# A change to a kernel

A Trainium2 kernel in raw Bass. Each change is traced through the code before it is run; then its result is given, and at the end why.

## The inputs

From the reference program:

~~~python
D_MODEL = 1024
BATCH = 1
SEQ = 128
DEPTH = 1
DEC_BATCH = 1
DEC_SEQ = 1024
PAST_LEN = 256
GRID_W = 64
EPS = 1e-6
HG_HEADS = 4
HG_DK = 128
HG_DV = 128
HG_KW = HG_HEADS * HG_DK
HG_VW = HG_HEADS * HG_DV
HG_CHUNK = 32
LRU_W = D_MODEL // 2
LRU_BLOCKS = 8
LRU_BW = LRU_W // LRU_BLOCKS
CONV_W = 4
LRU_C = 8.0
PK_HEADS = 8
N_KEYS = 128
N_EXPERTS = N_KEYS * N_KEYS
PK_TOPK = 16
PK_DQ = 256
PK_DH = PK_DQ // 2
PK_TOKEN_BLOCK = 128
IN_SIZES = (HG_KW, HG_KW, HG_KW, HG_VW, HG_VW, LRU_W, LRU_W, D_MODEL, D_MODEL)
IN_W = sum(IN_SIZES)
IN_SPLITS = tuple(sum(IN_SIZES[:i + 1]) for i in range(len(IN_SIZES) - 1))
kernel_name = 'hybrid_hgrn2_rglru_peer_diffusion_step'
_drawn_inputs = setup_inputs
def setup_inputs(seed: int = 0) -> dict:
    key = jax.random.key(seed)
    ks = jax.random.split(key, 32)
    D = D_MODEL
    def nrm(k, shape, s):
        return jax.random.normal(k, shape, jnp.float32) * s
    a_c = jax.random.uniform(ks[18], (DEPTH, 2, LRU_W), jnp.float32, 0.9, 0.999)
    sig = a_c ** (1.0 / LRU_C)
    lru_lambda = jnp.log(sig) - jnp.log1p(-sig)
    return {
        'x_prompt': nrm(ks[0], (BATCH, SEQ, D), 1.0),
        'x_sample': nrm(ks[1], (DEC_BATCH, DEC_SEQ, D), 1.0),
        'state_hgrn': nrm(ks[2], (DEC_BATCH, DEPTH, 2, HG_HEADS, HG_DK, HG_DV), 0.5),
        'state_rglru': nrm(ks[3], (DEC_BATCH, DEPTH, 2, LRU_W), 0.5),
        'c': nrm(ks[4], (DEC_BATCH, D), 1.0),
        'c_ctx': nrm(ks[5], (D,), 1.0),
        'w_mod': nrm(ks[6], (DEPTH, D, 6 * D), 0.5 * D ** -0.5),
        'b_mod': nrm(ks[7], (DEPTH, 6 * D), 0.01),
        'norm1': 1.0 + nrm(ks[8], (DEPTH, D), 0.02),
        'w_in': nrm(ks[9], (DEPTH, D, IN_W), D ** -0.5),
        'hg_lb_logits': nrm(ks[10], (2, DEPTH + 1, HG_KW), 0.5),
        'hg_norm': 1.0 + nrm(ks[11], (DEPTH, HG_DV), 0.02),
        'lru_conv_w': nrm(ks[12], (DEPTH, CONV_W, LRU_W), CONV_W ** -0.5),
        'lru_conv_b': nrm(ks[13], (DEPTH, LRU_W), 0.01),
        'lru_w_r': nrm(ks[14], (DEPTH, 2, LRU_BLOCKS, LRU_BW, LRU_BW), LRU_BW ** -0.5),
        'lru_b_r': nrm(ks[15], (DEPTH, 2, LRU_W), 0.01),
        'lru_w_i': nrm(ks[16], (DEPTH, 2, LRU_BLOCKS, LRU_BW, LRU_BW), LRU_BW ** -0.5),
        'lru_b_i': nrm(ks[17], (DEPTH, 2, LRU_W), 0.01),
        'lru_lambda': lru_lambda,
        'w_branch_a': nrm(ks[19], (DEPTH, HG_VW, D), HG_VW ** -0.5),
        'w_branch_b': nrm(ks[20], (DEPTH, LRU_W, D), LRU_W ** -0.5),
        'w_out': nrm(ks[21], (DEPTH, D, D), D ** -0.5),
        'norm2': 1.0 + nrm(ks[22], (DEPTH, D), 0.02),
        'pk_w_q': nrm(ks[23], (DEPTH, D, PK_HEADS * PK_DQ), D ** -0.5),
        'pk_sub_keys': nrm(ks[24], (DEPTH, 2, PK_HEADS, N_KEYS, PK_DH), PK_DH ** -0.5),
        'pk_u': nrm(ks[25], (DEPTH, N_EXPERTS, D), D ** -0.5),
        'pk_v': nrm(ks[26], (DEPTH, N_EXPERTS, D), PK_HEADS ** -0.5),
        'norm_f': 1.0 + nrm(ks[27], (D,), 0.02),
    }
def setup_inputs(seed=0):
    import zlib
    import numpy as np
    out = dict(_drawn_inputs(seed))
    spreads = {}
    factors = {'state_hgrn': 25.897,
     'state_rglru': 3.644,
     'norm1': 3.446,
     'hg_norm': 8.0,
     'lru_b_r': 41.112,
     'lru_b_i': 31.492,
     'norm2': 23.061,
     'norm_f': 9.453,
     'lru_conv_b': 4.316}
    for name, (base, spread) in spreads.items():
        noise = np.random.default_rng([zlib.crc32(name.encode()), seed]).standard_normal(out[name].shape)
        drawn = base * np.exp(spread * noise) if base else spread * noise
        out[name] = __import__('jax').numpy.asarray(drawn.astype(out[name].dtype))
    for name, factor in factors.items():
        out[name] = (out[name] * factor).astype(out[name].dtype)
    return out
~~~

## The kernel

This version passes the check below. Parts that the changes do not touch are left out, as marked.

~~~python
from contextlib import ExitStack
import numpy as np
import concourse.bass as bass
from concourse import mybir
ALU = mybir.AluOpType
ACT = mybir.ActivationFunctionType
F32 = mybir.dt.float32
I32 = mybir.dt.int32
U32 = mybir.dt.uint32
AX_X = mybir.AxisListType.X
P = 128
D = 1024
KD = D // P
N_CTX = 128
N_LAT = 1024
T = N_CTX + N_LAT
TILES = T // P
NCH = 3
CH = T // NCH
# ... lines 20 to 22 left out
HEADS = 4
CHUNK = 32
# ... lines 25 to 29 left out
MOD1 = 2 * D // 512
# ... lines 31 to 41 left out
HALF = P // 2
EARLY = 3
TA = EARLY * P
PIECE = 2 * P
# ... lines 46 to 53 left out
A_HB = A_OA + HEADS * T
A_W = A_HB + HEADS * T
A_BUF = A_W + NB * D
XR_W = T + 8
A_S = A_BUF + 17 * T + XR_W
NS = 12
A_ATT = A_S + NS * P
A_KET = A_ATT + 4 * P
A_SM = A_KET + 4 * P
A_WRI = A_SM + T + CHUNK
# ... lines 64 to 66 left out
A_MG = A_BUF
A_WM = A_W
WM = 24 * P
A_SIG = A_MG + KD * T
A_WO = A_END - KD * D
A_MOD = A_SIG + 4 * CH
A_SMALL = A_MOD + 6 * D
assert A_MOD + KD * 512 + 4 * 512 == A_SMALL and A_SMALL + 512 <= A_WO
assert A_WM + 2 * WM <= A_BUF and TA + 3 * PIECE == T
WM_STRIPS = 8
assert WM == WM_STRIPS * TA
A_KEY = 16 * D
A_XB = KD * D
assert A_XB + 4 * D <= A_KEY and A_KEY + 16 * P <= A_W and 9 * D <= KD * T
# ... lines 81 to 103 left out
def build(nc, xT, x_tok, cT, w_mod, b_mod, n1T, w_in, par, wri, s0, w_mg, w_out, n2, nf, w_q, keys,
          uv, y_out, hg_out, lru_out, mod_d, x1_d):
    ctx = ExitStack()
    sb = lambda name, shape, dt=F32: nc.alloc_sbuf_tensor(name, shape, dt)
    sem = lambda name: nc.alloc_semaphore(name)
    AR = sb("arena", [P, A_END])
    ident = sb("ident", [P, P])
# ... lines 111 to 116 left out
    sh1 = sb("sh1", [P, KD, 2])
    w1 = sb("w1", [P, KD, 2])
    eps = sb("eps", [P, 1])
    pick = sb("pick", [P, 2, 2])
    pr = sb("pr", [P, HEADS, NPAR])
    ps_ = sb("ps_", [P, HEADS, 40])
# ... lines 123 to 125 left out
    PS = nc.alloc_psum_tensor("ps", [P, 8, 512], F32)
    hT = AR[:, A_HT:A_OA].rearrange("p (k t) -> p k t", k=KD)
    oA = AR[:, A_OA:A_HB].rearrange("p (k t) -> p k t", k=HEADS)
    hB = AR[:, A_HB:A_W].rearrange("p (k t) -> p k t", k=HEADS)
    W = AR[:, A_W:A_BUF].rearrange("p (b k c) -> p b k c", b=NB, k=KD)
    buf = lambda n: AR[:, A_BUF + n * T:A_BUF + (n + 1) * T]
    Q, SG, K, CUM = buf(0), [buf(1), buf(2)], [buf(3), buf(4)], buf(5)
    QD, KI, KE = [buf(6), buf(7)], [buf(8), buf(9)], [buf(10), buf(11)]
    V, XC, R, I = buf(12), buf(13), [buf(14), buf(15)], [buf(16), AR[:, A_BUF + 17 * T + 0:A_BUF + 17 * T + 0 + T]]
    XR = AR[:, A_BUF + 17 * T:A_BUF + 17 * T + XR_W]
    S = AR[:, A_S:A_ATT].rearrange("p (n v) -> p n v", n=NS)
    ATT = AR[:, A_ATT:A_KET].rearrange("p (d n t) -> p d n t", d=2, n=2)
    KET = AR[:, A_KET:A_SM].rearrange("p (n k) -> p n k", n=2)
    SM = AR[:, A_SM:A_WRI]
    WRI = AR[:, A_WRI:A_S0].rearrange("p (g c) -> p g c", g=4)
    S0 = AR[:, A_S0:A_SF].rearrange("p (d v) -> p d v", d=2)
    SF = AR[:, A_SF:A_SF + 2 * P].rearrange("p (d v) -> p d v", d=2)
    WMOD = AR[:, A_BUF:A_BUF + MOD1 * 4096].rearrange("p (n k c) -> p n k c", n=MOD1, k=KD)
    a_mrow = A_BUF + MOD1 * 4096
    MROW, BROW = AR[:, a_mrow:a_mrow + 2 * D], AR[0:2, a_mrow + 2 * D:a_mrow + 4 * D]
# ... lines 146 to 156 stand in the diff
    MACC = [[AR[:, A_MOD + 4096 + 4 * 512:A_MOD + 4096 + 5 * 512], WMOD2[u][:, 0]] for u in range(2)]
    BROW2 = [AR[0:2, A_MOD + 4096 + n * 512:A_MOD + 4096 + (n + 1) * 512] for n in range(2, 4)]
    Vt = V.rearrange("p (t v) -> p t v", t=TILES)
    ROOT = [CUM, SG[1]]
    s_c, s_ms = sem("consts_ready"), sem("consts_step")
    l_x, l_c, l_b, s_silu = [sem(f"l_x{n}") for n in range(KD // 2)], sem("l_c"), sem("l_b"), sem("silu_ready")
    l_mw, l_mw2 = [sem(f"l_mw{c}") for c in range(MOD1)], [sem(f"l_mw_late{u}") for u in range(2)]
    m_ready, m_evac, s_dv = sem("mod_ready"), sem("mod_evac"), sem("dve_chain")
    tanh_w = sem("tanh_written")
    t_ready, w1_ready = sem("modT_ready"), sem("w1_ready")
# ... lines 167 to 195 left out
    def z_of(h, b, n):
        return PS[:, (h * ZC + b * NCH + n) % 2, 0:CH]
    def turned(n):
        return PS[:, (3, 6, 7)[n], 0:CH]
    def share(j):
        return PS[:, 3 + j, 0:P]
    OUT = PS[:, 7, 0:P]
# ... lines 203 to 227 left out
    WMG = [AR[:, A_WM + n * WM:A_WM + (n + 1) * WM].rearrange("p (b c) -> p b c", c=P) for n in range(2)]
    SIG = [[AR[:, A_SIG + (2 * n + g) * CH:A_SIG + (2 * n + g + 1) * CH] for g in range(2)] for n in range(2)]
    WOA = AR[:, A_WO:A_WO + KD * D].rearrange("p (k c) -> p k c", k=KD)
    bw = lambda n: AR[:, A_W + n * D:A_W + (n + 1) * D]
    MIXT = [bw(3), bw(3), bw(4)]
    H2A = [bw(6), bw(3), bw(4)]
    bm = lambda n: AR[:, A_MOD + n * D:A_MOD + (n + 1) * D]
    N2A, W2A, SH2A = bm(0), [bm(1), bm(3), bm(3)], [bm(2), bm(4), bm(4)]
    XA, G1A = [bw(0), bm(5), bw(2)], [bw(4), bw(5), bw(5)]
    strips = AR[:, 0:A_W].rearrange("p (s t) -> p s t", s=16)
    WMB_IN = [strips[:, u * WM_STRIPS:(u + 1) * WM_STRIPS, 0:TA] for u in range(2)]
    WMB = lambda u, w: strips[:, u * WM_STRIPS + w // 3, (w % 3) * P:(w % 3 + 1) * P]
# ... lines 240 to 246 left out
    YA, ZA = MG[:, :, 0:P], MG[:, :, P:2 * P]
    WOB = AR[:, 0:KD * D].rearrange("p (k c) -> p k c", k=KD)
    xb = lambda n: AR[:, A_XB + n * D:A_XB + (n + 1) * D]
    XB, MIXB, G1B = [xb(0), xb(1)], xb(2), xb(3)
# ... lines 251 to 265 stand in the diff
    small = [A_SMALL]
    def sm(*shape, dt=F32):
        n = int(np.prod(shape))
        ap = AR[:, small[0]:small[0] + n]
        small[0] += n
        assert small[0] <= A_WO
# ... lines 272 to 276 left out
    st, warm = sm(8), orms[:, 0:1]
# ... lines 278 to 298 left out
    h2_st, l_h2, st_sc, l_sc = sem("h2_stored"), sem("l_h2"), [sem("score_st0"), sem("score_st1")], sem("l_scores")
    l_g2, l_nf = sem("l_g2"), sem("l_nf")
    l_xn, l_xe, l_y = sem("l_xn"), sem("l_xe"), sem("l_sum")
    n_sq, n_sd, h2_r, h2t_r, h2t_e = sem("n_square"), sem("n_sd"), sem("h2_ready"), sem("h2T_ready"), sem("h2T_evac")
# ... lines 303 to 310 left out
    e_sq, e_sd, y_r, y_st = (sem(x) for x in ("end_square", "end_sd", "y_ready", "y_stored"))
    it_r, hv_r = sem("iota_ready"), sem("half_identities_ready")
    PAIR_STEPS, FRONT_STEPS, END_STEPS = 16, 2, 4
    END_ORDER = (2, 1, 3, 0, 4, 5, 6, 7, 8)
# ... lines 315 to 339 left out
    def stage_b_sp(sp, ends_out):
        def mod_weights(j, ks=slice(0, KD)):
            sp.dma_start(WMOD2[j % 2][:, ks], w_mod[j + MOD1][:, ks]).then_inc(l_mw2[j % 2], 16)
        def mod_bias(j):
            u = j % 2
            sp.dma_start(BROW2[u], b_mod[:, (j + MOD1) * 512:(j + MOD1 + 1) * 512]).then_inc(l_mw2[u], 16)
        for ks in (slice(1, KD), slice(0, 1)):
            mod_weights(0, ks)
        ends_out(HEADS - 1)
        mod_bias(0)
        sp.wait_ge(hg_done, HEADS * NCH)
# ... lines 351 to 353 left out
        sp.wait_ge(st_out, 48 * HEADS)
        sp.dma_start(WOA, w_out).then_inc(l_wo, 16)
        for j in range(KD):
            u = j % 2
            if j + 2 < KD:
# ... lines 359 to 362 left out
                sp.wait_ge(m_ready, j + 1 + MOD1)
# ... lines 364 to 366 left out
            sp.wait_ge(m_evac, j + 1 + MOD1)
            sp.dma_start(mod_d[:, (j + MOD1) * 512:(j + MOD1 + 1) * 512], MROW2[u]).then_inc(md_out[u], 16)
# ... lines 369 to 386 left out
        sp.wait_ge(m_evac, MODC)
# ... lines 388 to 396 left out
        for t in range(1, EARLY):
            sp.wait_ge(x1_r, t + 1)
            sp.dma_start(x1_d[t], XA[t]).then_inc(x1_a[t], 16)
        sp.wait_ge(h2_r, EARLY)
        sp.dma_start(h2_d, H2A[2]).then_inc(h2_st, 16)
        staged = [n for n, (i, t) in enumerate(QUERY_ORDER) if t]
        def score_in(t, i):
            u = staged.index(query_number(i, t))
            sp.wait_ge(c_pair, (t * PAIRS + i - 1) * PAIR_STEPS + 2)
            sp.wait_ge(st_sc[u % 2], 16 * (u // 2 + 1))
# ... lines 407 to 428 left out
        sp.dma_start(H2[0], h2_d).then_inc(l_h2, 16)
# ... lines 430 to 445 left out
        for t in range(EARLY, TILES):
# ... lines 447 to 450 left out
            sp.dma_start(x1_d[t], XB[t % 2]).then_inc(x1_a[t % 2], 16)
            if t + 2 < TILES:
                sp.wait_ge(x1_a[t % 2], 16 * ((t - EARLY) // 2 + 2))
                sp.dma_start(XB[t % 2], x_tok[t + 2]).then_inc(l_xa[t % 2], 16)
# ... lines 455 to 483 stand in the diff
                finished(1)
            elif t == EARLY + 1:
# ... lines 486 to 491 stand in the diff
    def stage_b_pool(pool):
        pool.wait_ge(m_ready, MODC)
        nc.gpsimd.iota(iota, pattern=[[1, TOPK]], base=0, channel_multiplier=0,
                       allow_small_or_imprecise_dtypes=True).then_inc(it_r, 1)
        for t in range(TILES):
            for s in range(SLOTS):
# ... lines 498 to 502 left out
                elif n == 5:
                    pool.wait_ge(h2_r, EARLY)
# ... lines 505 to 515 left out
    def stage_b_pe(pe, finish_heads):
        SOURCES = ((hT, 0, KD), (hT, KD, KD), (oA, 2 * KD, HEADS), (hB, 2 * KD + HEADS, HEADS))
        def merge_early(j, sources=range(4)):
# ... lines 519 to 523 left out
            for g in sources:
# ... lines 525 to 527 left out
                if j == 0 and g == 0:
                    pe.wait_ge(s_r, HEADS * NSU)
                    pe.wait_ge(o_a, HEADS * TI)
                if j == 0 and g == 2:
                    pe.wait_ge(hg_done, HEADS * NCH)
                    pe.wait_ge(lru_done, HEADS + 1)
                if j == 1 and g == 0:
                    pe.wait_ge(z_free, HEADS * ZC)
                if g == 3 and j:
                    pe.wait_ge(m_evac, MOD1 + j)
                for k in range(nk):
                    mm = nc.tensor.matmul(PS[:, 4 * (1 - u) + g, 0:TA], WMG[u][:, w0 + k, :], act_in[:, k, 0:TA],
# ... lines 540 to 542 left out
            mm.then_inc(mg_ready, 1)
        def mod_block(j):
# ... lines 545 to 548 left out
            for c in range(2):
                mm = nc.tensor.matmul(PS[0:2, 4 * u + 3, :], pick[:, c, :], MACC[u][c],
                                      start=(c == 0), stop=(c == 1))
            mm.then_inc(m_ready, 1)
        def mix(t, n, ks=range(KD)):
            wo, bank = (WOA, 2 * (t % 2) + n) if t < EARLY else (WOB, 4 + 2 * (1 - t % 2) + n)
            if n == 0 and ks[0] == 0:
                if t == 0:
                    pe.wait_ge(l_wo, 16)
                    pe.wait_ge(mg_free, KD)
                    pe.wait_ge(m_evac, MODC - 1)
# ... lines 560 to 564 left out
            for k in ks:
                mm = nc.tensor.matmul(PS[:, bank, :], MG[:, k, t * P:(t + 1) * P], wo[:, k, n * 512:(n + 1) * 512],
                                      start=(k == 0), stop=(k == KD - 1))
            if n == 1 and ks[-1] == KD - 1:
                mm.then_inc(mix_r, 1)
        def front(t):
            pe.wait_ge(h2_r, t + 1)
            rows, banks = (H2A[t], (6, 7)) if t < EARLY else (H2[t % 2], (4, 7))
            if t == 0:
                pe.wait_ge(m_evac, MODC)
# ... lines 575 to 581 left out
            for k in range(KD):
                mm = nc.tensor.transpose(PS[:, banks[k // 4], (k % 4) * P:(k % 4 + 1) * P],
                                         rows[:, k * P:(k + 1) * P], ident[:])
            mm.then_inc(h2t_r, 1)
        def queries_early(n, half):
# ... lines 587 to 593 left out
            for c in range(2):
                for k in range(KD):
                    mm = nc.tensor.matmul(PS[:, 4, half * PIECE + c * P:half * PIECE + (c + 1) * P],
                                          WQP[buf][:, k, c], H2TA[t][:, k, :],
                                          start=(k == 0), stop=(k == KD - 1))
            if half == 1:
                mm.then_inc(q_r, 1)
        def queries(t, i, c):
# ... lines 602 to 607 left out
            for k in range(KD):
                mm = nc.tensor.matmul(PS[:, 4, c * P:(c + 1) * P], WQ[:, k, (i * 4 + c) * P:(i * 4 + c + 1) * P],
                                      H2T[:, k, :], start=(k == 0), stop=(k == KD - 1))
            if c == 3:
                mm.then_inc(q_r, 1)
        def score(n, i):
# ... lines 614 to 621 left out
            for c in range(4):
                key = KEYA(i * 4 + c) if n < PAIRS * EARLY else KEYS[:, (i * 4 + c) * P:(i * 4 + c + 1) * P]
                mm = nc.tensor.matmul(PS[:, 6, c * P:(c + 1) * P], QTS[:, c * P:(c + 1) * P], key,
                                      start=True, stop=True)
            mm.then_inc(sc_r, 1)
        def merge_late(n):
# ... lines 628 to 632 left out
            for g, (act_in, w0, nk) in enumerate(SOURCES):
# ... lines 634 to 640 left out
                mm = nc.tensor.matmul(PS[:, 4 + g, 0:CH], WMB(j % 2, m), act_in[:, k, sl],
                                      start=(k == 0), stop=(k == nk - 1))
            if m == 2 * KD - 1:
                mm.then_inc(mg_gates, 1)
            elif m == 23:
                mm.then_inc(mg_ready, 1)
        def products(t, g):
# ... lines 648 to 654 left out
            for n in range(2):
                for turned in range(GRP):
                    s = (n0 + turned) % RING
                    for r in range(2):
                        rows = slice(r * HALF, (r + 1) * HALF)
                        c = (r + turned) % 2
                        mm = nc.tensor.matmul(PS[c * HALF:(c + 1) * HALF, 2 * r + n, :], DG[rows, s, :],
                                              RG[s][rows, D + n * 512:D + (n + 1) * 512],
                                              start=(g == 0), stop=(g == GROUPS - 1))
            mm.then_inc(v_used, GRP)
# ... lines 665 to 708 left out
    def stage_b_act(act):
        A = nc.scalar.activation
        for j in range(KD):
            act.wait_ge(mg_ready, j + 1)
            for g in range(2):
                ins = A(SIG[j % 2][g], PS[:, 4 * (1 - j % 2) + g, 0:TA], ACT.Sigmoid)
            ins.then_inc(mg_sig, 1)
        A(warm, eps[:], ACT.Sqrt)
        def row_norm(t):
            if t < EARLY:
                act.wait_ge(x1_r, t + 1)
# ... lines 720 to 726 stand in the diff
        def rows_out(t):
            act.wait_ge(h2t_r, t + 1)
            banks = (6, 7) if t < EARLY else (4, 7)
            to = H2TA[t] if t < EARLY else H2T
            for n in range(2):
                cp = A(to[:, 4 * n:4 * n + 4, :], PS[:, banks[n], :].rearrange("p (k c) -> p k c", c=P), ACT.Copy)
            cp.then_inc(h2t_e, 1)
        def queries_out(n):
# ... lines 735 to 737 left out
            A(QTS, PS[:, 4, :], ACT.Copy).then_inc(q_e, 1)
        staged = [n for n, (i, t) in enumerate(QUERY_ORDER) if t]
        def scores_out(n):
            act.wait_ge(sc_r, n + 1)
            to = SCS
            if n in staged:
                u = staged.index(n)
                to = STG[u % 2]
                if u >= 2:
                    act.wait_ge(st_sc[u % 2], 16 * (u // 2))
# ... lines 748 to 756 left out
            A(to, PS[:, 6, :], ACT.Copy).then_inc(sc_e, 1)
            if n in staged:
                i, t = QUERY_ORDER[n]
                act.wait_ge(sc_e, n + 1)
                act.dma_start(sc_d[t, i], to).then_inc(st_sc[u % 2], 16)
        def gates(t, i):
            act.wait_ge(top_r, t * PAIRS + i + 1)
            A(BEST, BEST, ACT.Exp).then_inc(ge_r, 1)
        def merge_late(c):
# ... lines 766 to 773 stand in the diff
                ins = A(SIG[c % 2][g], PS[:, 4 + g, 0:CH], ACT.Sigmoid)
            ins.then_inc(mg_sig, 1)
        def turned_sums(t):
            act.wait_ge(v_used, (t + 1) * SLOTS)
# ... lines 778 to 781 left out
            else:
                z = in_strips(ZB)
                if t == 2:
                    act.wait_ge(c_rows, 1)
                else:
                    act.wait_ge(y_r, END_ORDER.index(t))
            for r in range(2):
                to, fro = slice(r * HALF, (r + 1) * HALF), slice((1 - r) * HALF, (2 - r) * HALF)
                A(z[to], PS[fro, 2 * r:2 * r + 2, :].rearrange("p b (x c) -> p (b x) c", c=P), ACT.Copy)\
                    .then_inc(acc_free, 1)
        def end(k):
            act.wait_ge(e_sq, k + 1)
            A(st[:, 3:4], st[:, 2:3], ACT.Sqrt, bias=eps[:], scale=1.0 / D).then_inc(e_sd, 1)
        row_norm(0)
        act.dma_start(x1_d[0], XA[0]).then_inc(x1_a[0], 16)
        for r in range(2):
            rows = slice(r * HALF, (r + 1) * HALF)
            A(halves[rows], ident[rows, rows], ACT.Copy).then_inc(hv_r, 1)
# ... lines 800 to 813 left out
        b, after = Between(), Between()
# ... lines 815 to 831 left out
        for k, t in enumerate(END_ORDER[:-1]):
# ... lines 833 to 843 left out
    def stage_b_dve(dve):
        v = nc.vector
        def mod_sums(j, ks=range(KD)):
            u = j % 2
            dve.wait_ge(l_mw2[u], 48 * (j // 2 + 1))
            for k in ks:
                if k:
                    dve.wait_ge(m_sum, j * KD + k)
                elif j:
                    dve.wait_ge(m_ready, MOD1 + j)
                for c in range(2):
# ... lines 855 to 859 left out
                    else:
                        ins = v.scalar_tensor_tensor(out=MACC[u][c], in0=WMOD2[u][:, k], scalar=cs[:, k, c:c + 1],
                                                     in1=MACC[u][c], op0=ALU.mult, op1=ALU.add)
                ins.then_inc(m_sum, 1)
        def merged(n, bank, j, sl, width):
            sig = SIG[n % 2]
            for g in range(2):
                ins = v.tensor_tensor(sig[g][:, 0:width], PS[:, bank + g, 0:width], sig[g][:, 0:width], ALU.mult)
            ins.then_inc(mg_ch, 1)
            dve.wait_ge(mg_ch, n + 1)
            v.tensor_tensor(MG[:, j, sl], sig[0][:, 0:width], sig[1][:, 0:width], ALU.add).then_inc(mg_free, 1)
        dve.wait_ge(hg_done, HEADS * NCH)
        for j in range(KD):
# ... lines 873 to 878 left out
            dve.wait_ge(m_ready, MOD1 + j + 1)
            if j >= 2:
                dve.wait_ge(md_out[u], 16 * (j // 2))
            v.tensor_tensor(MROW2[u], PS[0:2, 4 * u + 3, :], BROW2[u], ALU.add).then_inc(m_evac, 1)
# ... lines 883 to 887 left out
        def x1(t):
# ... lines 889 to 899 left out
            v.tensor_tensor(o, PS[:, bank:bank + 2, :].rearrange("p b c -> p (b c)"), g1, ALU.mult).then_inc(mix_f, 1)
            dve.wait_ge(mix_f, t + 1)
            v.tensor_tensor(x, o, x, ALU.add).then_inc(x1_r, 1)
        def rows_ready(w2, n2_):
            v.scalar_tensor_tensor(out=w2, in0=w2, scalar=1.0, in1=n2_, op0=ALU.add, op1=ALU.mult)
        def front(t):
            ch = Chain(dve, c_front, t * FRONT_STEPS)
            dve.wait_ge(n_sd, t + 1)
# ... lines 908 to 914 stand in the diff
            assert ch.n == FRONT_STEPS
        class Top16:
            lo, hi = slice(0, 8), slice(8, 16)
            def __init__(self, ch, n, vals, idx, src, work):
# ... lines 919 to 939 left out
        class Pair:
# ... lines 941 to 955 left out
            def candidates(self):
# ... lines 957 to 959 left out
                self.ch(v.tensor_tensor(cand, sv[:, :, 0, :].unsqueeze(3).to_broadcast(four),
                                        sv[:, :, 1, :].unsqueeze(2).to_broadcast(four), ALU.add), alone=True)
# ... lines 962 to 980 left out
            def experts(self):
                ch, at = self.ch, self.at
                for z in range(2):
                    ins = v.tensor_reduce(EE[:, z], oh[z], AX_X, ALU.add)
                ch(ins)
                v.scalar_tensor_tensor(out=EIDX[self.tn % 3][:, at], in0=EE[:, 0].rearrange("p a k -> p (a k)"),
                                       scalar=float(NKEYS), in1=EE[:, 1].rearrange("p a k -> p (a k)"),
                                       op0=ALU.mult, op1=ALU.add)
                dve.wait_ge(ge_r, self.m + 1)
                ch(v.tensor_reduce(st[:, 5:7], BEST, AX_X, ALU.add))
                ch(v.reciprocal(st[:, 5:7], st[:, 5:7]))
                v.tensor_tensor(GATE[self.tn % 3][:, at].rearrange("p (a k) -> p a k", a=2), BEST,
                                st[:, 5:7].unsqueeze(2).to_broadcast([P, 2, TOPK]), ALU.mult).then_inc(pair_done, 1)
                dve.wait_ge(pair_done, self.m + 1)
                assert ch.n == PAIR_STEPS, ch.n
# ... lines 996 to 1009 left out
        class End:
            def __init__(self, t):
                self.t, self.k = t, END_ORDER.index(t)
                self.ch = Chain(dve, c_end, self.k * END_STEPS)
                self.y, self.z = (YA, ZA) if t < 2 else (in_strips(Y), in_strips(ZB))
            def read_sums(self):
# ... lines 1016 to 1022 left out
                for r in range(2):
                    rows = slice(r * HALF, (r + 1) * HALF)
                    v.tensor_copy(self.y[rows], PS[rows, 2 * r:2 * r + 2, :].rearrange("p b (x c) -> p (b x) c", c=P))\
                        .then_inc(acc_free, 1)
            def add_sums(self):
                dve.wait_ge(acc_free, 4 * (self.t + 1))
                ins = v.tensor_tensor(self.y, self.y, self.z, ALU.add)
# ... lines 1030 to 1033 left out
            def scale(self):
                g2 = G2B
                if self.t < 2:
                    dve.wait_ge(l_y, 16 if self.t == 1 else 32)
                    self.ch.n += 1
                    v.nop().then_inc(c_end, 1)
                    if self.t == 0:
                        dve.wait_ge(l_g2, 32)
                        g2 = ZB
# ... lines 1043 to 1052 stand in the diff
                self.ch(v.reciprocal(st[:, 7:8], st[:, 3:4]))
                v.scalar_tensor_tensor(out=Y, in0=Y, scalar=st[:, 7:8], in1=NFB, op0=ALU.mult,
                                       op1=ALU.mult).then_inc(y_r, 1)
                assert self.ch.n == END_STEPS, self.ch.n
# ... lines 1057 to 1085 left out
        def late_rows():
            dve.wait_ge(l_rows, 96)
            v.scalar_tensor_tensor(out=W2B, in0=W2B, scalar=1.0, in1=ZB, op0=ALU.add, op1=ALU.mult).then_inc(c_rows, 1)
# ... lines 1089 to 1100 left out
        dve.wait_ge(h2_r, EARLY)
        for n in range(TILES * GROUPS):
            t = n // GROUPS
            h2 = (H2A[0], H2A[1], H2[0])[t] if t < EARLY else H2[t % 2]
            if n == 2 * GROUPS:
                dve.wait_ge(l_h2, 16)
            for s in range(n * GRP, (n + 1) * GRP):
                dve.wait_ge(gathered[s % RING], 16 * (s // RING + 1))
                u = RG[s % RING][:, 0:D]
                ins = v.tensor_tensor_reduce(u, u, h2, 1.0, 0.0, ALU.mult, ALU.add, PRE[:, s % RING:s % RING + 1])
# ... lines 1111 to 1117 left out
            step()
    block = ctx.enter_context(nc.Block())
    @block.sync
    def _(sp):
# ... lines 1122 to 1130 stand in the diff
            sp.dma_start(W[:, b], w_in[h, b]).then_inc(l_w[b], 16)
        def gate_weights(h):
            for half in range(2):
                a = half * 64
# ... lines 1135 to 1149 left out
        for h in range(HEADS):
            last = h == HEADS - 1
# ... lines 1152 to 1167 left out
    def _(pool):
        ch = Chain(pool, s_ms)
        ch(nc.gpsimd.memset(ones[:], 1.0))
        ch(nc.gpsimd.affine_select(out=mask_f[:], in_=ones[:], compare_op=ALU.is_ge, fill=0.0, base=0,
                                   pattern=[[1, P]], channel_multiplier=-1))
        ch(nc.gpsimd.affine_select(out=mask_b[:], in_=ones[:], compare_op=ALU.is_ge, fill=0.0, base=0,
                                   pattern=[[-1, P]], channel_multiplier=1))
        ch(nc.gpsimd.affine_select(out=ident[:], in_=mask_f[:], compare_op=ALU.is_ge, fill=0.0, base=0,
                                   pattern=[[-1, P]], channel_multiplier=1))
        for m in (mask_f, mask_b):
            v = m[:].rearrange("p (c t) -> p c t", c=CPT)
            ch(nc.gpsimd.affine_select(out=v, in_=v, compare_op=ALU.is_ge, fill=0.0, base=0,
                                       pattern=[[-CHUNK, CPT], [0, CHUNK]], channel_multiplier=1))
            ch(nc.gpsimd.affine_select(out=v, in_=v, compare_op=ALU.is_ge, fill=0.0, base=CHUNK - 1,
                                       pattern=[[CHUNK, CPT], [0, CHUNK]], channel_multiplier=-1))
# ... lines 1183 to 1187 left out
        ch(nc.gpsimd.memset(AR[:, A_ATT:A_SM], 0.0))
        ch(nc.gpsimd.memset(AR[:, A_SM:A_WRI], 1.0))
        ch(nc.gpsimd.memset(SM.rearrange("p (n c) -> p n c", c=CHUNK)[:, :, 0:1], 0.0))
        nc.gpsimd.memset(AR[:, A_WRI:A_S0], 0.0).then_inc(s_c, 1)
        stage_b_pool(pool)
# ... lines 1193 to 1202 stand in the diff
            for k in range(KD):
                g = k % CPT
# ... lines 1205 to 1218 stand in the diff
                pe.wait_ge(on_r, h * NCH + n + 1)
                for u in range(CH // P):
                    t = n * (CH // P) + u
                    mm = nc.tensor.transpose(turned(n)[:, u * P:(u + 1) * P], K[0][:, t * P:(t + 1) * P], ident[:])
                mm.then_inc(nt_r, 1)
        for h in range(HEADS):
# ... lines 1225 to 1229 left out
            def project(b, n, ks=range(KD)):
# ... lines 1231 to 1235 left out
                if b == B_V:
                    for u in range(CH // P):
                        t = n * (CH // P) + u
                        for k in ks:
                            mm = nc.tensor.matmul(z[:, u * P:(u + 1) * P], hT[:, k, t * P:(t + 1) * P],
                                                  w[:, k, :], start=(k == 0), stop=(k == KD - 1))
                else:
                    for k in ks:
                        if h == 0 and b == B_FF:
                            pe.wait_ge(h_ready, n * KD + k + 1)
                        mm = nc.tensor.matmul(z, w[:, k, :], hT[:, k, n * CH:(n + 1) * CH],
                                              start=(k == 0), stop=(k == KD - 1))
                if ks[-1] == KD - 1:
                    mm.then_inc(z_ready, 1)
# ... lines 1250 to 1254 left out
            def lru_gates(it):
# ... lines 1256 to 1258 left out
                for swap in range(2):
                    g, n = divmod(2 * it + swap, NCH)
                    z = z_bank(B_GATES + g, n)
                    for a in range(2):
                        rows, to = half_of(a), half_of(a ^ swap)
                        mm = nc.tensor.matmul(z[to], WRI[rows, g, rows], XC[rows, n * CH:(n + 1) * CH],
                                              start=True, stop=True)
                    mm.then_inc(z_ready, 1)
# ... lines 1267 to 1272 left out
            def scores(it):
# ... lines 1274 to 1279 left out
                nc.tensor.transpose(PS[:, 2, 0:P], KE[d][:, sl], ident[:])
                nc.tensor.matmul(PS[:, 2, P:2 * P], KI[d][:, sl], QD[d][:, sl],
                                 start=True, stop=True).then_inc(ket_r, 1)
            def shares(it):
# ... lines 1284 to 1286 left out
                for j in range(CPT):
                    rows = slice(j * CHUNK, (j + 1) * CHUNK)
                    mm = nc.tensor.matmul(share(j), KET[rows, it % 2, 0:P], Vt[rows, tile_of(it), :],
                                          start=True, stop=True)
                mm.then_inc(ds_r, 1)
            def outputs(it):
# ... lines 1293 to 1297 left out
                for jj in range(CPT):
                    j = jj if d == 0 else CPT - 1 - jj
                    st, cnt = reads[it, jj]
                    if cnt is not None:
                        pe.wait_ge(s_r, h * NSU + cnt)
                    c = slice(tt * P + j * CHUNK, tt * P + (j + 1) * CHUNK)
                    mm = nc.tensor.matmul(OUT[j * CHUNK:(j + 1) * CHUNK], QD[d][:, c], st,
                                          start=False, stop=True)
                mm.then_inc(o_r, 1)
# ... lines 1307 to 1319 left out
        stage_b_pe(pe, lambda: turn_head(HEADS - 1))
    @block.scalar
    def _(act):
# ... lines 1323 to 1339 left out
        for n in range(NCH):
            act.wait_ge(ssq_r, n + 1)
            A(RS[:, n * CH:(n + 1) * CH], PS[:, 3 + n, 0:CH], ACT.Sqrt, bias=eps[:], scale=1.0 / D).then_inc(sd_r, 1)
        for c in range(MOD1):
            act.wait_ge(m_ready, c + 1)
            A(MROW[:, c * 512:(c + 1) * 512], PS[:, MOD_BANK[c], :], ACT.Copy).then_inc(m_evac, 1)
        act.wait_ge(h_ready, KD)
        act.wait_ge(s_c, 2)
        for h in range(HEADS):
# ... lines 1349 to 1383 left out
            def ket_out(it):
# ... lines 1385 to 1388 left out
                A(KET[:, it % 2, :], PS[:, 2, 0:2 * P], ACT.Copy).then_inc(ket_e, 1)
# ... lines 1390 to 1441 left out
    def _(dve):
        v = nc.vector
        ch = Chain(dve, s_dv)
# ... lines 1445 to 1448 left out
        v.tensor_tensor(ps_[:, :, 4:8].rearrange("p h (d l) -> p h d l", d=2), lg,
                        ps_[:, :, 0:2].unsqueeze(3).to_broadcast([P, HEADS, 2, 2]), ALU.subtract)
# ... lines 1451 to 1455 left out
        v.tensor_scalar(ps_[:, :, 18:20], ps_[:, :, 16:18], 1.0, None, ALU.add).then_inc(pa[2], 1)
        ch(v.tensor_tensor(ps_[:, :, 2:4], ex[:, :, :, 0], ex[:, :, :, 1], ALU.add))
        ch(v.reciprocal(ps_[:, :, 2:4], ps_[:, :, 2:4]))
        ch(v.tensor_tensor(ps_[:, :, 24:26], ex[:, :, :, 0], ps_[:, :, 2:4], ALU.mult))
        v.tensor_scalar(ps_[:, :, 26:28], ps_[:, :, 24:26], -1.0, 1.0, ALU.mult, ALU.add)
        ch(v.tensor_scalar(ps_[:, :, 22:24], ps_[:, :, 18:20], -1.0, None, ALU.add))
        ch(v.tensor_scalar(ps_[:, :, 28:30], ps_[:, :, 22:24], 0.0, None, ALU.is_equal))
        ch(v.tensor_tensor(ps_[:, :, 22:24], ps_[:, :, 22:24], ps_[:, :, 28:30], ALU.add))
        ch(v.reciprocal(ps_[:, :, 22:24], ps_[:, :, 22:24]))
        dve.wait_ge(pa[3], 1)
        ch(v.tensor_tensor(ps_[:, :, 20:22], ps_[:, :, 20:22], ps_[:, :, 28:30], ALU.add))
        ch(v.tensor_tensor(ps_[:, :, 20:22], ps_[:, :, 20:22], ps_[:, :, 22:24], ALU.mult))
        ch(v.tensor_tensor(ps_[:, :, 20:22], ps_[:, :, 20:22], ps_[:, :, 16:18], ALU.mult))
        ch(v.tensor_scalar(ps_[:, :, 30:32], lam, -1.0, 0.0, ALU.mult, ALU.max))
        ch(v.tensor_tensor(ps_[:, :, 20:22], ps_[:, :, 20:22], ps_[:, :, 30:32], ALU.add))
        v.tensor_scalar(ps_[:, :, 34:36], ps_[:, :, 20:22], LRU_C / 2, None, ALU.mult)
        v.tensor_scalar(ps_[:, :, 36:38], ps_[:, :, 20:22], -LRU_C, None, ALU.mult).then_inc(pa[4], 1)
# ... lines 1473 to 1478 stand in the diff
            else:
                dve.wait_ge(sq_a, k)
                ins = v.tensor_tensor(SS, SS, SQ[k % 2], ALU.add)
            ins.then_inc(sq_a, 1)
# ... lines 1483 to 1489 left out
            ch(ins)
        def modulated(n):
            for k in range(KD):
                for s, sl in ((0, slice(0, N_CTX)), (1, slice(N_CTX, CH))) if n == 0 else ((1, third(n)),):
                    ins = v.tensor_scalar(hT[:, k, sl], hT[:, k, sl], w1[:, k, s:s + 1], sh1[:, k, s:s + 1],
                                          ALU.mult, ALU.add)
                ins.then_inc(h_ready, 1)
        roots(0)
        normed(0)
# ... lines 1499 to 1508 stand in the diff
        normed(2)
        modulated(2)
        dve.wait_ge(s_c, 2)
        v.memset(ef[:], 0.0).then_inc(lru_done, 1)
        for h in range(HEADS):
            def forget(d):
                dve.wait_ge(z_free, h * ZC + NCH * ((B_FF, B_FB)[d] + 1))
                ch(v.tensor_scalar(SG[d], SG[d], ps_[:, h, 26 + d:27 + d], ps_[:, h, 24 + d:25 + d],
                                   ALU.mult, ALU.add))
                v.tensor_scalar(K[d], SG[d], -1.0, 1.0, ALU.mult, ALU.add).then_inc(f_r[d], 1)
            def sums(d):
# ... lines 1520 to 1522 left out
                if d == 0:
                    ins = v.tensor_tensor_scan(CUM, SM[:, 0:T], SG[0], 0.0, ALU.mult, ALU.add)
                else:
                    ins = v.tensor_tensor_scan(CUM[:, ::-1], SM[:, 1:T + 1][:, ::-1], SG[1][:, ::-1], 0.0,
                                               ALU.mult, ALU.add)
                ins.then_inc(cum_r[d], 1)
                dve.wait_ge(cum_r[d], h + 1)
                cv = CUM.rearrange("p (c t) -> p c t", t=CHUNK)
                e = CHUNK - 1 if d == 0 else 0
                v.tensor_tensor(KE[d].rearrange("p (c t) -> p c t", t=CHUNK),
                                cv[:, :, e:e + 1].to_broadcast([P, NCK, CHUNK]), cv,
# ... lines 1534 to 1551 left out
            for j in range(4):
                for a, o, n in ((0, 0, N_CTX), (N_CTX + 3, N_CTX, N_LAT)):
                    xs, xo = XR[:, a + j:a + j + n], XC[:, o:o + n]
                    cw = pr[:, h, P_CW + j:P_CW + j + 1]
                    if j == 0:
                        ins = v.tensor_scalar(xo, xs, cw, pr[:, h, P_CB:P_CB + 1], ALU.mult, ALU.add)
                    else:
                        ins = v.scalar_tensor_tensor(out=xo, in0=xs, scalar=cw, in1=xo, op0=ALU.mult,
                                                     op1=ALU.add)
# ... lines 1561 to 1565 left out
            def lru(it):
# ... lines 1567 to 1569 left out
                if part == 0:
                    dve.wait_ge(t2_r[d], h + 1)
                    v.tensor_tensor(I[d], I[d], XC, ALU.mult)
                    ch(v.scalar_tensor_tensor(out=ROOT[d], in0=R[d], scalar=1.0, in1=ROOT[d], op0=ALU.add,
# ... lines 1574 to 1576 left out
                else:
                    for a, n, first in ((0, N_CTX, 0.0), (N_CTX, N_LAT, pr[:, h, P_H0 + d:P_H0 + d + 1])):
# ... lines 1579 to 1581 left out
                        ins = v.tensor_tensor_scan(views[0], views[1], views[0], first, ALU.mult, ALU.add)
                    ch(ins)
            O = K[0]
            def out_of(it):
# ... lines 1586 to 1590 left out
                else:
                    v.tensor_tensor(o, OUT, o, ALU.add).then_inc(o_a, 1)
# ... lines 1593 to 1595 left out
            for it in range(TI):
# ... lines 1597 to 1603 left out
                for jj in range(CPT):
# ... lines 1605 to 1607 left out
                    st, cnt = reads[it, jj]
# ... lines 1609 to 1612 left out
                    ins = v.scalar_tensor_tensor(out=to, in0=st, scalar=dec[:, d, c:c + 1],
                                                 in1=share(j), op0=ALU.mult, op1=ALU.add)
# ... lines 1615 to 1693 left out
~~~

## The check

Each version is built for the chip and then run in the instruction-level simulator with its race detector on. The run must end, and the outputs must be finite and agree with the reference within bounds. A version can fail by a data race, a semaphore race, a deadlock, NaN or inf, wrong values, a read of memory that it has not written, or a refusal by the build. The simulator fills memory that was never written with NaN and refuses most reads of bytes that still belong to an earlier tile.

## Change 1, to the kernel above

~~~diff
--- before.py
+++ after.py
@@ -146,11 +146,12 @@
     a_cs = a_mrow + 4 * D
     CSP = AR[:, a_cs:a_cs + KD * CHUNK].rearrange("p (k c) -> p k c", c=CHUNK)
     GSUM = AR[:, a_cs + KD * CHUNK:a_cs + KD * CHUNK + 2]
+    BT = AR[:, a_cs + KD * CHUNK + 2:a_cs + KD * CHUNK + 2 + 4 * KD].rearrange("p (s k c) -> p s k c", s=2, c=2)
     a_sq = A_OA
     SQ = [AR[:, a_sq + n * T:a_sq + (n + 1) * T] for n in range(2)]
     RS, SS = (AR[:, a_sq + n * T:a_sq + (n + 1) * T] for n in (2, 3))
     MOD_BANK = (0, 1, 6, 7)
-    assert a_cs + KD * CHUNK + 2 <= A_ATT and 4 <= HEADS
+    assert a_cs + KD * CHUNK + 2 + 4 * KD <= A_ATT and 4 <= HEADS
     MG = AR[:, A_MG:A_SIG].rearrange("p (k t) -> p k t", k=KD)
     WMOD2 = [AR[:, A_MOD:A_MOD + 4096].rearrange("p (k c) -> p k c", k=KD), MG[:, :, TA:TA + 512]]
     MROW2 = [AR[0:2, A_MOD + 4096 + n * 512:A_MOD + 4096 + (n + 1) * 512] for n in range(2)]
@@ -251,15 +252,17 @@
     WQ = AR[:, 0:A_KEY].rearrange("p (k c) -> p k c", k=KD)
     KEYS = AR[:, A_KEY:A_KEY + 16 * P]
     st2 = lambda n: AR[:, A_MG + n * D:A_MG + (n + 1) * D]
-    XN, XE, H2T_, W2B, SH2B, G2B, NFB, Y, ZB = [st2(n) for n in range(9)]
+    X_A, X_B, H2T_, W2B, SH2B, G2B, NFB, Y, ZB = [st2(n) for n in range(9)]
+    XR3 = [X_A, X_B, AR[:, A_SIG:A_SIG + D]]
+    x_home = lambda t: XR3[t % EARLY] if t >= EARLY or t == 0 else XR3[2]
     H2T = H2T_.rearrange("p (k t) -> p k t", k=KD)
     H2 = [bw(6), bw(3)]
     RG = [AR[:, A_WO + n * 2 * D:A_WO + (n + 1) * 2 * D] for n in range(4)]
     RG += [AR[:, A_MOD + n * 2 * D:A_MOD + (n + 1) * 2 * D] for n in range(3)] + [AR[:, A_W + 4 * D:A_W + 6 * D]]
     SC_, CD_ = bw(0), bw(1)
     DG = bw(2)[:, 0:RING * HALF].rearrange("p (s c) -> p s c", s=RING)
-    QTS = AR[:, A_SIG + 512:A_SIG + 1024]
-    STG = [bw(2)[:, 512:1024], AR[:, A_SIG + 1024:A_SIG + 1536]]
+    QTS = AR[:, A_SIG + 1024:A_SIG + 1536]
+    STG = [bw(2)[:, 512:1024], AR[:, A_SIG + 512:A_SIG + 1024]]
     SCS, SCW = SC_[:, 0:512], SC_[:, 512:1024]
     CAND, CANDW = CD_[:, 0:512], CD_[:, 512:1024]
     OH = [CD_[:, 0:512], CD_[:, 512:1024]]
@@ -455,29 +458,30 @@
         for u in range(2):
             sp.wait_ge(x1_a[u], 16 * ((TILES - EARLY) // 2 + 1))
         sp.wait_ge(sum_st, 32)
-        sp.dma_start(XN, x1_d[EARLY]).then_inc(l_xn, 16)
+        sp.dma_start(x_home(EARLY), x1_d[EARLY]).then_inc(l_xn, 16)
         sp.dma_start(W2B, row(mod_d[1, 4 * D:5 * D])).then_inc(l_rows, 16)
         sp.dma_start(ZB, row(n2)).then_inc(l_rows, 16)
         sp.dma_start(SH2B, row(mod_d[1, 3 * D:4 * D])).then_inc(l_rows, 16)
         for n in range(4):
             sp.dma_start(WQ[:, 2 * n:2 * n + 2, :], w_q[:, 2 * n:2 * n + 2, :]).then_inc(l_wq, 16)
-        sp.dma_start(XE, x1_d[END_ORDER[0]]).then_inc(l_xe, 16)
+        sp.dma_start(x_home(END_ORDER[0]), x1_d[END_ORDER[0]]).then_inc(l_xe, 16)
         sp.dma_start(G2B, row(mod_d[1, 5 * D:6 * D])).then_inc(l_g2, 16)
         sp.dma_start(NFB, row(nf)).then_inc(l_nf, 16)
         sp.wait_ge(h2_r, EARLY + 1)
-        sp.dma_start(XN, x1_d[EARLY + 1]).then_inc(l_xn, 16)
+        sp.dma_start(x_home(EARLY + 1), x1_d[EARLY + 1]).then_inc(l_xn, 16)
         def finished(k):
             sp.wait_ge(y_r, k + 1)
             sp.dma_start(y_out[END_ORDER[k]], Y).then_inc(y_st, 16)
-            if k + 1 < TILES:
-                sp.dma_start(XE, x1_d[END_ORDER[k + 1]]).then_inc(l_xe, 16)
+            if k + 1 < TILES and END_ORDER[k + 1] < EARLY:
+                early = END_ORDER[k + 1]
+                sp.dma_start(x_home(early), x1_d[early]).then_inc(l_xe, 16)
+        def residual_in(t):
+            sp.wait_ge(h2_r, t)
+            sp.dma_start(x_home(t), x1_d[t]).then_inc(l_xn, 16)
         def sum_in(k):
             sp.wait_ge(y_st, 16 * k)
             sp.dma_start(Y, sum_d[END_ORDER[k]]).then_inc(l_y, 16)
         for t in range(EARLY, TILES):
-            if t + 2 < TILES:
-                sp.wait_ge(h2_r, t + 2)
-                sp.dma_start(XN, x1_d[t + 2]).then_inc(l_xn, 16)
             finished(END_ORDER.index(t - 1))
             if t == EARLY:
                 sum_in(1)
@@ -486,6 +490,8 @@
                 sp.dma_start(ZB, row(mod_d[0, 5 * D:6 * D])).then_inc(l_g2, 16)
                 sum_in(3)
                 finished(3)
+            if t + 2 < TILES:
+                residual_in(t + 2)
         finished(TILES - 1)
         sp.wait_ge(y_st, 16 * TILES)
         sp.wait_ge(st_out, 48 * HEADS)
@@ -720,7 +726,7 @@
                 x, junk = XA[t], H2A[t]
             else:
                 act.wait_ge(l_xn, 16 * (t - EARLY + 1))
-                x, junk = XN, H2T_
+                x, junk = x_home(t), H2T_
             A(junk, x, ACT.Square, accum_out=st[:, 0:1]).then_inc(n_sq, 1)
             act.wait_ge(n_sq, t + 1)
             A(st[:, 1:2], st[:, 0:1], ACT.Sqrt, bias=eps[:], scale=1.0 / D).then_inc(n_sd, 1)
@@ -766,8 +772,7 @@
             act.wait_ge(mg_gates, c + 1)
             if c < 2:
                 act.wait_ge(sc_r, len(QUERY_ORDER))
-                if c:
-                    act.wait_ge(st_sc[1], 16 * 4)
+                act.wait_ge(st_sc[1], 16 * 4)
             else:
                 act.wait_ge(mg_free, KD + c - 1)
             for g in range(2):
@@ -908,7 +913,7 @@
             if t < EARLY:
                 x, w2, sh2, h2 = XA[t], W2A[t], SH2A[t], H2A[t]
             else:
-                x, w2, sh2, h2 = XN, W2B, SH2B, H2[t % 2]
+                x, w2, sh2, h2 = x_home(t), W2B, SH2B, H2[t % 2]
             ch(v.reciprocal(st[:, 4:5], st[:, 1:2]))
             ch(v.scalar_tensor_tensor(out=h2, in0=x, scalar=st[:, 4:5], in1=w2, op0=ALU.mult, op1=ALU.mult))
             v.tensor_tensor(h2, h2, sh2, ALU.add).then_inc(h2_r, 1)
@@ -1043,10 +1048,11 @@
                 dve.wait_ge(l_g2, 16)
                 self.ch(v.tensor_tensor(Y, Y, g2, ALU.mult))
             def residual(self):
-                dve.wait_ge(l_xe, 16 * (self.k + 1))
-                self.ch(v.tensor_tensor(Y, Y, XE, ALU.add))
+                if self.t < EARLY:
+                    dve.wait_ge(l_xe, 16 * (EARLY - self.t))
+                self.ch(v.tensor_tensor(Y, Y, x_home(self.t), ALU.add))
             def square(self):
-                v.tensor_tensor_reduce(XE, Y, Y, 1.0, 0.0, ALU.mult, ALU.add, st[:, 2:3]).then_inc(e_sq, 1)
+                v.tensor_tensor_reduce(x_home(self.t), Y, Y, 1.0, 0.0, ALU.mult, ALU.add, st[:, 2:3]).then_inc(e_sq, 1)
             def norm(self):
                 dve.wait_ge(e_sd, self.k + 1)
                 dve.wait_ge(l_nf, 16)
@@ -1122,9 +1128,9 @@
         sp.dma_start(cs[:], cT).then_inc(l_c, 16)
         sp.dma_start(n1[:], n1T).then_inc(l_c, 16)
         sp.dma_start(pr[:], par.rearrange("h p n -> p h n")).then_inc(l_par, 16)
+        sp.dma_start(BROW, b_mod[:, 0:2 * D]).then_inc(l_b, 16)
         for k in range(0, KD, 2):
             sp.dma_start(hT[:, k:k + 2], xT[:, k:k + 2]).then_inc(l_x[k // 2], 16)
-        sp.dma_start(BROW, b_mod[:, 0:2 * D]).then_inc(l_b, 16)
         for c in range(MOD1):
             sp.dma_start(WMOD[:, c], w_mod[c]).then_inc(l_mw[c], 16)
         def weights(h, b):
@@ -1193,10 +1199,20 @@
     @block.tensor
     def _(pe):
         pe.wait_ge(s_c, 1)
+        pe.wait_ge(l_b, 16)
+        for n in range(2 * KD):
+            mm = nc.tensor.transpose(PS[:, 2, 2 * n:2 * n + 2], BROW[:, n * P:(n + 1) * P], ident[0:2, 0:2])
+        mm.then_inc(t_ready, 1)
         pe.wait_ge(sq_a, KD)
         for n in range(NCH):
             nc.tensor.matmul(PS[:, 3 + n, 0:CH], ones[:], SS[:, n * CH:(n + 1) * CH],
                              start=True, stop=True).then_inc(ssq_r, 1)
+        def turn_rows(c):
+            pe.wait_ge(m_evac, c + 1)
+            for n in range(4 * c, 4 * c + 4):
+                mm = nc.tensor.matmul(PS[:, 2, 64 + 2 * n:66 + 2 * n], MROW[:, n * P:(n + 1) * P], GSUM,
+                                      start=True, stop=True)
+            return mm
         pe.wait_ge(s_silu, 1)
         for c in range(MOD1):
             pe.wait_ge(l_mw[c], 16)
@@ -1205,14 +1221,9 @@
                 mm = nc.tensor.matmul(PS[g * CHUNK:(g + 1) * CHUNK, MOD_BANK[c], :], CSP[:, k, :], WMOD[:, c, k, :],
                                       start=(k < CPT), stop=(k >= KD - CPT))
             mm.then_inc(m_ready, 1)
-        pe.wait_ge(l_b, 16)
-        for n in range(2 * KD):
-            if n % 4 == 0:
-                pe.wait_ge(m_evac, n // 4 + 1)
-            nc.tensor.matmul(PS[:, 2, 2 * n:2 * n + 2], BROW[:, n * P:(n + 1) * P], ident[0:2, 0:2],
-                             start=True, stop=False)
-            mm = nc.tensor.matmul(PS[:, 2, 2 * n:2 * n + 2], MROW[:, n * P:(n + 1) * P], GSUM,
-                                  start=False, stop=True)
+            if c:
+                turn_rows(c - 1)
+        mm = turn_rows(MOD1 - 1)
         mm.then_inc(t_ready, 1)
         def turn_head(h):
             for n in range(NCH):
@@ -1473,6 +1484,9 @@
         dve.wait_ge(s_c, 1)
         v.tensor_reduce(GSUM, ident[:].rearrange("p (g c) -> p c g", c=CHUNK)[:, 0:2, :], AX_X, ALU.add)
         for k in range(KD):
+            if k == KD - 1:
+                dve.wait_ge(t_ready, 1)
+                v.tensor_copy(BT, PS[:, 2, 0:4 * KD].rearrange("p (s k c) -> p s k c", s=2, c=2))
             dve.wait_ge(sq_r, k + 1)
             if k == 0:
                 ins = v.tensor_copy(SS, SQ[0])
@@ -1499,10 +1513,10 @@
         roots(1)
         normed(1)
         roots(2)
-        dve.wait_ge(t_ready, 1)
-        mt = PS[:, 2, 0:4 * KD].rearrange("p (s k c) -> p s k c", s=2, c=2)
-        v.tensor_copy(sh1[:], mt[:, 0])
-        ch(v.tensor_scalar(w1[:], mt[:, 1], 1.0, None, ALU.add))
+        dve.wait_ge(t_ready, 2)
+        mt = PS[:, 2, 64:64 + 4 * KD].rearrange("p (s k c) -> p s k c", s=2, c=2)
+        v.tensor_tensor(sh1[:], mt[:, 0], BT[:, 0], ALU.add)
+        ch(v.scalar_tensor_tensor(out=w1[:], in0=mt[:, 1], scalar=1.0, in1=BT[:, 1], op0=ALU.add, op1=ALU.add))
         ch(v.tensor_tensor(w1[:], w1[:], n1[:].unsqueeze(2).to_broadcast([P, KD, 2]), ALU.mult))
         modulated(0)
         modulated(1)
~~~

### Trace

1. Hunks in order.
- 146: new `BT`, 32 words behind `GSUM`; the assert widens.
- 251: `XN, XE` become `X_A, X_B`; `XR3[2]` is `A_SIG:A_SIG+1024`; `x_home`; `QTS` and `STG[1]` swap places.
- 455, 486: SP loads go to `x_home`; `l_xe` loads only for early tiles; `residual_in(t+2)` moves behind `finished`.
- 720, 908: ACT `row_norm` and DVE `front` read `x_home(t)`.
- 766: `st_sc[1] >= 64` also for c = 0.
- 1043: `End.residual` and `square` use `x_home`; new `l_xe` counts.
- 1122: `BROW` load moves earlier (`l_b`).
- 1193, 1205: PE transposes `BROW` into bank 2 columns 0:32; `turn_rows` writes columns 64:96; `t_ready` gets two increments.
- 1473, 1499: DVE copies bank 2 into `BT`; `sh1`, `w1` add `BT`.

2. Homes. `x_home`: t=0 X_A, 1 XR3[2], 2 XR3[2], 3 X_A, 4 X_B, 5 XR3[2], 6 X_A, 7 X_B, 8 XR3[2]. `END_ORDER` is (2, 1, 3, 0, 4, 5, 6, 7, 8).

3. SP by hand, with `y_r` counting finished ends.
- Prologue: x3 into X_A (`l_xn` 16), x2 into XR3[2] (`l_xe` 16), then after `h2_r >= 4` x4 into X_B (`l_xn` 32).
- t=3: `finished(0)` waits `y_r >= 1` and loads x1 into XR3[2] (`l_xe` 32). End 2 squared into that buffer before its `y_r`, so the overwrite is ordered. The printed `finished(1)` waits `y_r >= 2`; its next tile is 3, so no load. `residual_in(5)` then writes XR3[2] after end 1.
- t=4: `finished(2)` waits `y_r >= 3` (end 3) and loads x0 into X_A (`l_xe` 48). `finished(3)` waits `y_r >= 4` (end 0). `residual_in(6)` writes X_A after end 0.
- t=5: `finished(4)`, `y_r >= 5` (end 4); x7 into X_B.
- t=6: `finished(5)`, `y_r >= 6` (end 5); x8 into XR3[2].
- t=7, 8: stores only.
Each reload follows the end of the previous tenant of that home.

4. Waits on `l_xe`: `16 * (EARLY - t)` is 16, 32, 48 for t = 2, 1, 0, which is the load order of step 3. Can a later load fill an earlier count? The second load needs `y_r >= 1`, behind DVE's wait for 16; the third needs `y_r >= 3`. One load is in flight at a time. On `l_xn`, `residual_in(t)` waits `h2_r >= t`, produced by `front(t-1)`, which follows ACT's wait for the previous value. For t >= 3 `residual` has no wait; DVE's `front(t)` waited `n_sd`, which follows ACT's `l_xn` wait, so the data is present.

5. Does the later issue deadlock? x5 now needs `y_r >= 2` (ends 2 and 1), x6 needs `y_r >= 4`. `row_norm(5)` and `front(5)` block on x5. If DVE or ACT placed them ahead of those ends in program order, a cycle would form. The interleaving (lines 800 to 843, 1057 to 1117) is left out. The printed lines show no cycle.

6. The `A_SIG` region. CH = 1152/3 = 384, so `SIG` spans 1536 words: `SIG[0]` 0:768, `SIG[1]` 768:1536. New `STG[1]` 512:1024 overlaps `SIG[0][1]` and `SIG[1][0]`; new `QTS` 1024:1536 overlaps `SIG[1]`. `merge_late` waits `sc_r >= len(QUERY_ORDER)` and now `st_sc[1] >= 64` for both c = 0 and 1, which covers both tenants. XR3[2] covers 0:1024, clear of `QTS`. Its first load follows `x1_a[u] >= 64`, the stores of late x1 tiles, which derive from `MG` and so from `merged`, the last reader of `SIG`. The exact `mix` waits are left out.

7. `BT` placement. `BROW` ends at `a_mrow + 4*D = a_cs`; `CSP` 256 words, `GSUM` 2, `BT` 32. `a_cs = A_BUF + 4*4096 + 4096 = A_BUF + 20480`; `BT` ends at +20770. `A_S = A_BUF + 19584 + 1160 = +20744` and `A_ATT = +22280`, so the assert holds. `BT` reaches 26 words into `S`, used only in the head loop, after DVE has consumed `BT`; the first writer of `S` is left out.

8. Operands. `transpose(PS[:, 2, 2n:2n+2], BROW[:, ...], ident[0:2, 0:2])`: input [2, 128], output [128, 2], fp32 throughout, identity of 2 rows. `l_b` and `s_c >= 1` precede it. `tensor_tensor(sh1, mt[:, 0], BT[:, 0])` and the `scalar_tensor_tensor` each take one PSUM input, inside the limit of one that the Trainium skill (PSUM — Partial Sum Buffer) states. Shapes are [P, 8, 2].

9. Bank 2, writer against reader. DVE copies columns 0:32 after `t_ready >= 1`. Can `turn_rows` write the same bank during that copy? The copy precedes the k = 7 add in DVE's queue, but carries no increment. The add increments `sq_a` to 8; PE has `wait_ge(sq_a, KD)` before `turn_rows`. The same PSUM page states that the VectorE queue is strict FIFO, so the 32-element copy starts ahead of the add, whose completion releases PE. This is the closing line, by queue order plus a semaphore. No cycle: the transposes need only `s_c` and `l_b`. `start=True` clears bits, not data, and each `turn_rows` matmul is a complete group.

10. `t_ready`. The first increment comes after the transposes, the second after `turn_rows(3)`. Can the wait for 1 be met by the second? The second follows `sq_a >= 8`, which follows DVE's wait for 1. It cannot. Other waiters on `t_ready` are not printed.

11. `turn_rows` counts, MOD1 = 4. c=1: `m_ready` 2, `turn_rows(0)` waits `m_evac >= 1`, n = 0..3, columns 64:72. c=3: `turn_rows(2)`, `m_evac >= 3`. Last: `turn_rows(3)`, `m_evac >= 4`, n = 12..15, columns 88:96. ACT's evacuation c needs `m_ready >= c+1`, given earlier, and `ssq_r`, also earlier. ACT reads banks 0, 1, 6, 7 and 3 to 5, never 2. `GSUM` is written before the `sq_a` chain. The removed block took `l_b` and `m_evac` waits; both reappear.

12. `BT` read after write on one engine. The Trainium skill (VectorE: DVE Perf Modes) warns that consecutive DVE ops need a semaphore for this. Between copy and read, the later add increments `sq_a`, PE waits on it and increments `t_ready` to 2, and DVE has `wait_ge(t_ready, 2)`. The chain orders the read. Values: `sh1 = m + b`, `w1 = (m + 1) + b`, equal to the former sums up to rounding.

13. Weighing. No printed line shows a fault. Possible ones rest on omitted lines: a deadlock from the later x5 and x6 loads, then a race in the `A_SIG` region. The riskiest new access is `turn_rows` writing bank 2 after DVE's `BT` copy, closed by `pe.wait_ge(sq_a, KD)`. The version is expected to pass.

Verdict before the run: it passes the check (chance of passing: 72 in 100).

### Result

The version passed the check. It also gave the right result on a Trainium2 chip.

## Why change 1 passed

A near version failed with a data race:

~~~text
PsumBankConflict: PSUM bank conflict (core 0): PE WRITE(ps) and the earlier DVE READ(ps) both use PSUM bank 2, partitions 0-31, and nothing orders them: the earlier instruction is DVE instruction #30 and engine PE is only synchronized with DVE instructions through #29.
Prior Instruction I-19113 : DVE TensorCopy wait:S[modT_ready]>=1 out=[dt.float32@arena_set+46338:[[51624, 128], [1, 32]]] in=[dt.float32@ps_set+1024:[[4096, 128], [1, 32]]]  update:S[dve_chain]++1
[cut]
~~~

From that version to this one:

~~~diff
--- before.py
+++ after.py
@@ -1129,7 +1129,7 @@
         sp.dma_start(n1[:], n1T).then_inc(l_c, 16)
         sp.dma_start(pr[:], par.rearrange("h p n -> p h n")).then_inc(l_par, 16)
+        sp.dma_start(BROW, b_mod[:, 0:2 * D]).then_inc(l_b, 16)
         for k in range(0, KD, 2):
             sp.dma_start(hT[:, k:k + 2], xT[:, k:k + 2]).then_inc(l_x[k // 2], 16)
-        sp.dma_start(BROW, b_mod[:, 0:2 * D]).then_inc(l_b, 16)
         for c in range(MOD1):
             sp.dma_start(WMOD[:, c], w_mod[c]).then_inc(l_mw[c], 16)
@@ -1485,4 +1485,7 @@
         v.tensor_reduce(GSUM, ident[:].rearrange("p (g c) -> p c g", c=CHUNK)[:, 0:2, :], AX_X, ALU.add)
         for k in range(KD):
+            if k == KD - 1:
+                dve.wait_ge(t_ready, 1)
+                v.tensor_copy(BT, PS[:, 2, 0:4 * KD].rearrange("p (s k c) -> p s k c", s=2, c=2))
             dve.wait_ge(sq_r, k + 1)
             if k == 0:
@@ -1506,6 +1509,4 @@
                                           ALU.mult, ALU.add)
                 ins.then_inc(h_ready, 1)
-        dve.wait_ge(t_ready, 1)
-        ch(v.tensor_copy(BT, PS[:, 2, 0:4 * KD].rearrange("p (s k c) -> p s k c", s=2, c=2)))
         roots(0)
         normed(0)
~~~

The weakest place is PSUM bank 2. DVE's `tensor_copy(BT, PS[:, 2, 0:4 * KD]...)` reads columns 0:32, and PE's `turn_rows` writes columns 64:96. The Trainium skill (PSUM — Partial Sum Buffer) states the rule: two engines in one bank and quadrant at once collide, even on disjoint columns. The message agrees, naming bank 2, partitions 0-31.

The copy's position protects it. Under `if k == KD - 1` it stands ahead of the add that takes `sq_a` to 8, and PE passes `pe.wait_ge(sq_a, KD)` before any `turn_rows`. By the message's wording, the checker counts PE as synchronized with every DVE instruction up to the one it waited on, and that range now includes the copy.

In the near version the same copy stood after that loop, just before `roots(0)`. It was DVE instruction #30 (I-19113), while PE was synchronized only through #29, likely the last `sq_a` add. Its wait on `modT_ready` orders it after the transposes only, and no printed PE line waits on `dve_chain`, which it incremented. The message is cut before the PE instruction; the writer is likely the first matmul of `turn_rows(0)`. The near version on a chip: not run.

The trace in hindsight. Step 11's "never 2" is too wide: in the head loop ACT's `ket_out` reads `PS[:, 2, 0:2 * P]`. Step 9 decided it: it named bank 2, the `BT` copy and `pe.wait_ge(sq_a, KD)`. The near version's message confirms the bank and the copy; that this wait orders them follows from the code and the diff. It claimed start order from the FIFO queue; that the later add's increment covers the copy for the checker comes from the message. Recounts agree: `BT` ends at +20770, `A_S` +20744, `A_ATT` +22280, `l_xe` 16, 32, 48, columns 64:72 to 88:96. Step 7 omitted that `BT`, starting at +20738, also covers the last 6 words of `XR`. Steps 5, 6, 7 and 10 rested on left-out lines. The run settles them for the check: no deadlock from the later x5 and x6 loads, and no race reported in the `A_SIG` region, on `S` or on `t_ready`.

To carry over. When a change splits one PSUM bank into an early result that DVE copies out and a later PE write to other columns, check that the copy, or a DVE compute instruction behind it, carries an increment that PE waits on before that write. Disjoint columns in the same bank and quadrant give no protection.
